# Conditioned transformer block: sparse and latent attention, then a squared-ReLU MLP

A Trainium2 kernel in Tile, and a series of changes to it. Each change is traced through the code, then its result is given.

The kernel holds the input as eight `[128, 512]` tiles `xt`, with features on partitions and tokens along the free dimension. `Stats` sums squares on ScalarE and VectorE, and `rstd` reduces them over partitions with TensorE matmuls; `ada_dot` computes the conditioning columns from `cb`, the row `crow` repeated in all partitions. Most projections split weights and activations into high and low parts and use three matmuls per product, through weight tags `w_raw`, `w_hi` and `w_lo` with 4, 3 and 3 slots. Attention follows the step list `ORDER`, then come the output projection and four groups of the MLP, with the tail of the `w_out` projection and of the last group run in two token halves. Tile places the semaphores from the reads and writes of each tile, gives a tile a slot of its tag at its first write, and frees the slot after its last access.

## The inputs

The reference program's inputs, by name, type and shape:

~~~text
x: float32 [1, 512, 1024]
c: float32 [1, 1024]
w_ada: float32 [1, 1024, 6144]
b_ada: float32 [1, 6144]
g_mix: float32 [1, 1024]
w_in: float32 [1, 1024, 4024]
pe_ck: float32 [1, 32, 64]
w_ck1: float32 [1, 2048, 256]
w_ck2: float32 [1, 256, 64]
pe_cv: float32 [1, 32, 64]
w_cv1: float32 [1, 2048, 256]
w_cv2: float32 [1, 256, 64]
g_cq: float32 [1, 384]
w_uq: float32 [1, 384, 768]
g_ckv: float32 [1, 256]
w_uk: float32 [1, 256, 512]
w_uv: float32 [1, 256, 512]
w_o_nsa: float32 [1, 512, 1024]
w_o_mla: float32 [1, 512, 1024]
w_out: float32 [1, 1024, 1024]
g_mlp: float32 [1, 1024]
w_fc1: float32 [1, 1024, 4096]
w_fc2: float32 [1, 4096, 1024]
g_final: float32 [1024]
~~~

## The kernel

This version passes the check below.

~~~python
from contextlib import ExitStack
import numpy as np
import concourse.bass as bass
import concourse.tile as tile
from concourse import mybir
from concourse._compat import with_exitstack
F32 = mybir.dt.float32
F32R = mybir.dt.float32r
BF16 = mybir.dt.bfloat16
AF = mybir.ActivationFunctionType
ALU = mybir.AluOpType
PSUM = bass.MemoryType.PSUM
P = 128
S = 512
D = 1024
KT = D // P
NQ = S // P
ALL = slice(0, S)
HALVES = (slice(0, S // 2), slice(S // 2, S))
NSA_SCALE = 64 ** -0.5
MLA_SCALE = 96 ** -0.5
EPS = 1e-6
BIG = 1e30
C_BADA, C_GMIX, C_GMLP, C_GFIN, C_GCQ, C_GCKV, C_END = 0, 48, 56, 64, 72, 75, 77
PB = dict(acc=2, s=2, t=2, o=1, m=1)
NB = dict(raw=4, hi=3, lo=3, p=5, pT=3, qst=2, tmp=5, N=20)
CB0 = 2
NH1 = 4
NH2 = 4
NPRE = 4
FAR = 2
EV = "va"
NA = ["-"]
ORDER = "s0 f0 f1 t0 t1 s1 v0 h c s2 v1 w0 w1 q s3 v2 w2 k p v3 w3 a0 b0 a1 b1 m0 a2 b2 m1 a3 b3 m2 m3 g16"
@with_exitstack
def block_kernel(ctx: ExitStack, tc: tile.TileContext, d):
    nc = tc.nc
    sb = ctx.enter_context(tc.tile_pool(name="sb", bufs=1))
    ps = ctx.enter_context(tc.tile_pool(name="ps", bufs=1, space=PSUM))
    def psum(tag):
        bufs = PB[tag]
        return ps.tile([P, S], F32, name="ps_" + tag, tag=tag, bufs=bufs)
    def slot(tag, bufs):
        def get(name, dt=F32):
            return sb.tile([P, S], dt, name=name, tag=tag, bufs=bufs)
        return get
    big_a = slot("A", 16)
    big_x = slot("X", 8)
    big_n = slot("N", NB["N"])
    small_c = slot("C", 3)
    def tmp(name):
        return sb.tile([P, S], F32, name=name, tag="tmp", bufs=NB["tmp"])
    def f(ap):
        return ap.bitcast(F32)
    def wtile(shape=(P, 1024)):
        return sb.tile(list(shape), F32, name="w_raw", tag="w_raw", bufs=NB["raw"])
    start = ExitStack()
    start.enter_context(tc.manual_schedule())
    cols = sb.tile([P, C_END], F32, name="cols")
    nc.gpsimd.dma_start(cols, d["cols"])
    ident = sb.tile([P, P], F32, name="ident")
    nc.gpsimd.dma_start(ident, d["ident"])
    xt = [big_x(f"x{k}") for k in range(KT)]
    crow = sb.tile([P, 2, S], F32, name="crow", tag="kk", bufs=4)[0:1].rearrange("p a b -> p (a b)")
    nc.scalar.dma_start(crow, d["crow"])
    for k in range(KT):
        nc.sync.dma_start(xt[k], d["xT"][k])
    cb = sb.tile([P, D], F32, name="cb", tag="cb")
    ones = sb.tile([P, P], F32, name="ones")
    nc.vector.memset(ones, 1.0)
    epsc = sb.tile([P, 1], F32, name="epsc")
    nc.vector.memset(epsc, EPS)
    nc.scalar.activation(epsc, epsc, AF.Sqrt)
    nc.vector.memset(epsc, EPS)
    mod = sb.tile([P, 48], F32, name="mod")
    modb = sb.tile([P, 48], F32, name="modb")
    amix = sb.tile([P, KT], F32, name="amix")
    amlp = sb.tile([P, KT], F32, name="amlp")
    def ada_dot(col, early=False):
        if early:
            w = sb.tile([P, 1280], F32, name="w_ada", tag="p", bufs=NB["p"])[:, 0:D]
        else:
            w = wtile()
        nc.sync.dma_start(w, d["w_ada"][col])
        junk = sb.tile([P, D], BF16, name="junk", tag="pT", bufs=NB["pT"])
        nc.vector.scalar_tensor_tensor(junk, w, 1.0, cb, op0=ALU.mult, op1=ALU.mult,
                                       accum_out=mod[:, col:col + 1])
    badd = sb.tile([P, 16], F32, name="badd")
    def scale_col(out, col, k, g):
        nc.vector.scalar_tensor_tensor(out[:, k:k + 1], mod[:, col:col + 1], badd[:, (k if g == C_GMIX else 8 + k):(k if g == C_GMIX else 8 + k) + 1],
                                       cols[:, g + k:g + k + 1], op0=ALU.add, op1=ALU.mult)
    def bias_col(col, n=1, scale=None):
        nc.vector.tensor_tensor(modb[:, col:col + n], mod[:, col:col + n],
                                cols[:, C_BADA + col:C_BADA + col + n], op=ALU.add)
    class Stats:
        def __init__(self, n):
            self.n, self.k, self.done = n, 0, {}
        def add(self, src, join=False, tok=ALL):
            sq = tmp("sq")[:, tok]
            nc.scalar.activation(sq, src[:, tok], AF.Square)
            if tok is ALL:
                self.k += 1
                k = self.k
                self.parts = self.put(k, getattr(self, "parts", []), sq, join)
            else:
                k = self.done.get(tok.start, (self.k, None))[0] + 1
                old = self.done[tok.start][1] if tok.start in self.done else [a[:, tok] for a in self.parts]
                self.done[tok.start] = (k, self.put(k, old, sq, join))
        def put(self, k, parts, sq, join):
            if k == 1:
                return [sq]
            if k < self.n - 1 or join:
                nc.vector.tensor_add(sq, parts[0], sq)
                return [sq]
            return parts + [sq]
        def rstd(self, tag="m", tag2="m", tok=ALL):
            pc = psum(tag)
            parts = self.parts if tok is ALL else self.done[tok.start][1]
            NQ = (tok.stop - tok.start) // P
            for j, a in enumerate(parts):
                for i in range(NQ):
                    nc.tensor.matmul(pc[:, i:i + 1], a[:, i * P:(i + 1) * P], ones[:, 0:1],
                                     start=(j == 0 and i == 0), stop=(j == len(parts) - 1), skip_group_check=True)
            s = sb.tile([P, 4], F32, name="rs_s", tag="rs_s", bufs=2)[:, :NQ]
            nc.scalar.activation(s, pc[:, :NQ], AF.Sqrt, bias=epsc, scale=1.0 / (self.n * P))
            v = sb.tile([P, 4], F32, name="rs_v", tag="rs_v", bufs=2)[:, :NQ]
            nc.vector.tensor_scalar(v, pc[:, :NQ], 0.5 / (self.n * P), 0.5 * EPS, op0=ALU.mult, op1=ALU.add)
            r = sb.tile([P, 4], F32, name="rs_r", tag="rs_r", bufs=2)[:, :NQ]
            nc.vector.reciprocal(r, s)
            nc.vector.tensor_tensor(v, v, r, op=ALU.mult)
            nc.vector.scalar_tensor_tensor(s, s, 0.5, v, op0=ALU.mult, op1=ALU.add)
            nc.vector.reciprocal(r, s)
            pb = psum(tag2)
            for i in range(NQ):
                nc.tensor.transpose(pb[:, i * P:(i + 1) * P], r[:, i:i + 1].to_broadcast([P, P]), ident)
            return pb[:, :NQ * P]
    def wsplit(src, shape, far=False):
        n = int(np.prod(shape))
        raw = wtile()
        nc.sync.dma_start(raw[:, :n], src)
        if far:
            hi = sb.tile([P, 1280], F32R, name="wp_hi", tag="p", bufs=NB["p"])
            lo = sb.tile([P, 1280], F32R, name="wp_lo", tag="p", bufs=NB["p"])
        else:
            hi = sb.tile([P, 1024], F32R, name="w_hi", tag="w_hi", bufs=NB["hi"])
            lo = sb.tile([P, 1024], F32R, name="w_lo", tag="w_lo", bufs=NB["lo"])
        with tc.high_priority():
            nc.scalar.activation(hi[:, :n], raw[:, :n], AF.Copy)
            nc.vector.tensor_tensor(lo[:, :n], raw[:, :n], f(hi[:, :n]), op=ALU.subtract)
        pat = "p (a b) -> p a b" if len(shape) == 2 else "p (a b c) -> p a b c"
        kw = dict(zip("abc", shape))
        return hi[:, :n].rearrange(pat, **kw), lo[:, :n].rearrange(pat, **kw)
    def split(name, src, get):
        hi = get(name + "h", F32R)
        lo = get(name + "l", F32R)
        nc.scalar.activation(hi, src, AF.Copy)
        nc.vector.tensor_tensor(lo, src, f(hi), op=ALU.subtract)
        return hi, lo
    def mm3(out, w, x, first, last):
        nc.tensor.matmul(out, w[0], x[0], start=first, stop=False)
        nc.tensor.matmul(out, w[0], x[1], start=False, stop=False)
        nc.tensor.matmul(out, w[1], x[0], start=False, stop=last)
    def dense(out, unit, rhs, tok=ALL):
        hi, lo = unit
        n = len(rhs)
        for k in range(n):
            mm3(out[:, tok], (hi[:, k], lo[:, k]), (rhs[k][0][:, tok], rhs[k][1][:, tok]), k == 0, k == n - 1)
    for j, c0 in enumerate((0, 24)):
        nc.vector.tensor_scalar(badd[:, 8 * j:8 * j + 8],
                                cols[:, C_BADA + c0:C_BADA + c0 + 16].rearrange("p (k two) -> p k two", two=2)[:, :, 0],
                                1.0, None, op0=ALU.add)
    st0 = Stats(KT)
    warm = psum("s")
    for k in range(KT):
        st0.add(xt[k])
        if k < 4:
            nc.tensor.matmul(warm, ones, xt[k], start=True, stop=True)
        if k in (CB0, CB0 + 1):
            half = slice(S * (k - CB0), S * (k - CB0) + S)
            pc = psum("t")
            nc.tensor.matmul(pc, ones[0:1], crow[:, half], start=True, stop=True)
            nc.scalar.activation(cb[:, half], pc, AF.Copy)
    rb = st0.rstd("m", "o")
    ada_dot(0, True)
    NG0 = 7
    g0_ps = [psum(t) for t in ("acc", "acc", "s", "s", "t", "t", "m")]
    h = []
    NW = NG0 * P
    for k in range(KT):
        if k:
            ada_dot(2 * k, True)
        scale_col(amix, 2 * k, k, C_GMIX)
        ada_dot(2 * k + 1, True)
        bias_col(2 * k + 1)
        raw = wtile()
        nc.sync.dma_start(raw[:, :NW], d["w_g0"][k])
        a_k = amix[:, k:k + 1]
        shc = modb[:, 2 * k + 1:2 * k + 2]
        hh = big_a(f"hh{k}", F32R)
        hl = big_a(f"hl{k}", F32R)
        whi = sb.tile([P, 1024], F32R, name="w_hi", tag="w_hi", bufs=NB["hi"])
        wlo = sb.tile([P, 1024], F32R, name="w_lo", tag="w_lo", bufs=NB["lo"])
        nc.scalar.activation(whi[:, :NW], raw[:, :NW], AF.Copy)
        if k == 0:
            nc.vector.scalar_tensor_tensor(xt[k], xt[k], a_k, rb, op0=ALU.mult, op1=ALU.mult)
            nc.scalar.activation(hh, xt[k], AF.Identity, bias=shc)
            nc.vector.tensor_tensor(wlo[:, :NW], raw[:, :NW], f(whi[:, :NW]), op=ALU.subtract)
            nc.vector.scalar_tensor_tensor(hl, xt[k], shc, f(hh), op0=ALU.add, op1=ALU.subtract)
            rstd_b = tmp("rstd_sb")
            nc.scalar.activation(rstd_b, rb, AF.Copy)
        else:
            nc.gpsimd.tensor_tensor(xt[k], xt[k], rstd_b, op=ALU.mult)
            nc.scalar.activation(hh, xt[k], AF.Identity, bias=shc, scale=a_k)
            nc.vector.tensor_tensor(wlo[:, :NW], raw[:, :NW], f(whi[:, :NW]), op=ALU.subtract)
            nc.vector.tensor_scalar(xt[k], xt[k], a_k, shc, op0=ALU.mult, op1=ALU.add)
            nc.vector.tensor_tensor(hl, xt[k], f(hh), op=ALU.subtract)
        h.append((hh, hl))
        for w, v in ((whi, hh), (wlo, hh), (whi, hl)):
            for n in range(NG0):
                nc.tensor.matmul(g0_ps[n], w[:, n * P:(n + 1) * P], v, start=(k == 0 and w is whi and v is hh),
                                 stop=(k == KT - 1 and v is hl))
    start.close()
    distm = big_n("distm")
    nc.sync.dma_start(distm, d["distm"])
    kt_rope = tmp("kt_rope")
    nc.sync.dma_start(kt_rope[0:64], d["kt_rope"])
    pe2 = sb.tile([P, 2, 16], F32, name="pe2")
    nc.sync.dma_start(pe2, d["pe2"])
    kh = [sb.tile([P, 2, S], F32R, name=f"kh{g}", tag="kk", bufs=4) for g in range(2)]
    kl = [sb.tile([P, 2, S], F32R, name=f"kl{g}", tag="kk", bufs=4) for g in range(2)]
    def split_keys(br, pz):
        for g in range(2):
            r = slice(64 * g, 64 * g + 64)
            for o in (slice(0, 64), slice(64, P)):
                nc.scalar.activation(kh[g][o, br], pz[r], AF.Copy)
            for o in (slice(0, 64), slice(64, P)):
                nc.vector.tensor_tensor(kl[g][o, br], pz[r], f(kh[g][o, br]), op=ALU.subtract)
    qn = []
    for j in range(4):
        t = big_n(f"qn{j}")
        evac_q = nc.scalar.activation(t, g0_ps[j], AF.Copy, scale=-NSA_SCALE)
        qn.append(t)
        if j == 0:
            split_keys(0, g0_ps[4])
            split_keys(1, g0_ps[5])
    krs = big_n("krs")
    nc.vector.tensor_tensor(krs[0:64], g0_ps[6][0:64], kt_rope[0:64], op=ALU.mult)
    zg = tmp("zg")
    nc.vector.tensor_copy(zg[64:96], g0_ps[6][64:96])
    rsel = sb.tile([64, P], F32, name="rsel", tag="rep", bufs=2)
    nc.sync.dma_start(rsel, d["rsel"])
    pk = psum("m")
    nc.tensor.matmul(pk, rsel, krs[0:64], start=True, stop=True)
    krot = krs
    nc.vector.tensor_copy(krot, pk)
    gates = sb.tile([P, NQ, 24], F32, name="gates")
    pg = psum("m")
    for i in range(NQ):
        nc.tensor.transpose(pg[:, i * 32:i * 32 + 32], zg[64:96, i * P:(i + 1) * P], ident[64:96, 64:96])
    nc.scalar.activation(gates, pg[:, :NQ * 32].rearrange("p (i c) -> p i c", c=32)[:, :, 0:24],
                         AF.Tanh, scale=0.5)
    nc.vector.tensor_scalar(gates, gates, 0.5, 0.5, op0=ALU.mult, op1=ALU.add)
    def z_unit(u):
        w = wsplit(d["w_z"][u], (KT, P))
        pz = psum("acc")
        dense(pz, w, h)
        return pz
    vt = []
    def v_tiles(br):
        pz = z_unit(2 + br)
        zv = tmp("zv")
        nc.scalar.activation(zv, pz, AF.Copy)
        pt = psum("m")
        for kb in range(NQ):
            nc.tensor.transpose(pt[:, kb * P:(kb + 1) * P], zv[:, kb * P:(kb + 1) * P], ident)
        v = big_n(f"v{br}")
        nc.vector.tensor_copy(v, pt)
        vt.append(v)
    def soft(pp, n, bias, scale, o, nm, sm):
        nc.vector.tensor_tensor_reduce(out=o, in0=pp, in1=bias[:, S - n:S], scale=scale, scalar=3e38,
                                       op0=ALU.add, op1=ALU.min, accum_out=nm)
        nc.scalar.activation(o, o, AF.Exp, bias=nm, scale=-1.0, accum_out=sm)
    def p_tile():
        pt = sb.tile([P, 1280], F32, name="p", tag="p", bufs=NB["p"])
        aps, off = [], 0
        for i in range(NQ):
            aps.append(pt[:, off:off + P * (i + 1)])
            off += P * (i + 1)
        nm = sb.tile([P, NQ], F32, name="nm", tag="nm", bufs=8)
        sm = sb.tile([P, NQ], F32, name="sm", tag="sm", bufs=8)
        return aps, nm, sm
    def normalise(aps, sm, gate):
        r = sb.tile([P, NQ], F32, name="rc", tag="rc", bufs=8)
        nc.vector.reciprocal(r, sm)
        if gate is not None:
            nc.vector.tensor_tensor(r, r, gate, op=ALU.mult)
        pat = NA[norm_n[0] % len(NA)]
        norm_n[0] += 1
        for i in range(NQ):
            if str(i) in pat:
                nc.scalar.activation(aps[i], aps[i], AF.Copy, scale=r[:, i:i + 1])
            else:
                nc.vector.tensor_scalar(aps[i], aps[i], r[:, i:i + 1], None, op0=ALU.mult)
    evac_n = [0]
    norm_n = [0]
    def evac(dst, src):
        evac_n[0] += 1
        if EV[evac_n[0] % len(EV)] == "a":
            nc.scalar.activation(dst, src, AF.Copy)
        else:
            nc.vector.tensor_copy(dst, src)
    def p_transposed(aps):
        out = [None] * NQ
        for grp in ((0,), (1, 3), (2,)):
            pp = psum("t")
            off = 0
            pos = []
            for kb in grp:
                pos.append(off)
                for i in range(kb, NQ):
                    nc.tensor.transpose(pp[:, off:off + P], aps[i][:, kb * P:(kb + 1) * P], ident)
                    off += P
            t = sb.tile([P, S], F32, name="pT", tag="pT", bufs=NB["pT"])
            evac(t[:, :off], pp[:, :off])
            for kb, o in zip(grp, pos):
                out[kb] = t[:, o:o + (NQ - kb) * P]
        return out
    def flat_tiles(b):
        pz = z_unit(b)
        cz = [tmp(f"cz{g}") for g in range(2)]
        for g in range(2):
            r = slice(64 * g, 64 * g + 64)
            nc.scalar.activation(cz[g][0:64], pz[r], AF.Copy)
            nc.scalar.activation(cz[g][64:128, 0:S - 1], pz[r, 1:S], AF.Copy)
        out = []
        for half in range(2):
            fl = big_n(f"flat{b}{half}").rearrange("p (m g b) -> p m g b", m=8, g=2)
            nc.gpsimd.memset(fl[:, :, :, 31:32], 0.0)
            for g in range(2):
                src = cz[g][:, 16 * half:16 * half + 496].rearrange("p (b m two) -> p m b two", b=31, two=2)
                nc.vector.tensor_tensor(fl[:, :, g, 0:31], src[:, :, :, 0],
                                        pe2[:, b, 8 * half:8 * half + 8, None].to_broadcast([P, 8, 31]),
                                        op=ALU.add)
            out.append(fl)
        return out
    w2 = sb.tile([P, 2, 2, 64], F32, name="w2")
    kcp = sb.tile([P, 64], F32, name="kcp")
    vcp = big_n("vcp").rearrange("p (r c) -> p r c", r=4)
    hid = {}
    def hidden(fk, fv):
        nc.sync.dma_start(w2, d["w_c2"])
        ph = psum("m")
        for u in range(8):
            raw = wtile((P, 2, 2, 256))
            nc.sync.dma_start(raw, d["w_c1"][u])
            for mm in range(2):
                m = 2 * u + mm
                for b, fl in enumerate((fk, fv)):
                    nc.tensor.matmul(ph[64 * b:64 * b + 64, 0:256],
                                     fl[m // 8][:, m % 8].rearrange("p g b -> p (g b)"), raw[:, b, mm],
                                     start=(m == 0), stop=(m == 15), skip_group_check=True)
        th = sb.tile([P, 256], F32, name="th", tag="th")
        nc.scalar.activation(th, ph[:, 0:256], AF.Tanh, scale=0.5)
        nc.vector.scalar_tensor_tensor(th, th, 1.0, ph[:, 0:256], op0=ALU.add, op1=ALU.mult)
        pt = psum("m")
        for n in range(2):
            nc.tensor.transpose(pt[:, n * P:(n + 1) * P], th[:, n * P:(n + 1) * P], ident)
        hd = sb.tile([P, 2, 2, 2, 32], F32, name="hd", tag="hd")
        nc.vector.tensor_copy(hd.rearrange("p n k g b -> p (n k g b)"), pt[:, 0:256])
        pk = psum("m")
        for g in range(2):
            for n in range(2):
                nc.tensor.matmul(pk[64 * g:64 * g + 64, 0:32], w2[:, 0, n], hd[:, n, 0, g],
                                 start=(n == 0), stop=(n == 1), skip_group_check=True)
        nc.gpsimd.memset(kcp, 0.0)
        for g in range(2):
            nc.scalar.activation(kcp[64 * g:64 * g + 64, 32 * g:32 * g + 32], pk[64 * g:64 * g + 64, 0:32],
                                 AF.Copy, scale=0.5)
        pv = psum("m")
        nc.gpsimd.memset(vcp, 0.0)
        for g in range(2):
            for n in range(2):
                rep = sb.tile([P, 4, 32], F32, name="rep", tag="rep", bufs=2)
                nc.gpsimd.tensor_copy(rep, hd[:, n, 1, g, :][:, None, :].to_broadcast([P, 4, 32]))
                nc.tensor.matmul(pv[:, 64 * g:64 * g + 64], rep.rearrange("p r b -> p (r b)"),
                                 w2[:, 1, n], start=(g == 0 and n == 0), stop=(n == 1),
                                 skip_group_check=True)
        for r in range(4):
            nc.vector.tensor_scalar(vcp[32 * r:32 * r + 32, r], pv[32 * r:32 * r + 32, 0:P], 0.5, None,
                                    op0=ALU.mult)
    pct = [None, None]
    def cmp_softmax():
        dc = [big_n(f"biasc{i}") for i in range(2)]
        for i in range(2):
            nc.sync.dma_start(dc[i], d["biasc"][i])
        for g in range(2):
            pct[g] = big_n(f"pct{g}")
        for ii in range(2):
            pp = psum("m")
            for i2 in range(2):
                i = 2 * ii + i2
                for hl in range(4):
                    c0 = 256 * i2 + 64 * hl
                    nc.tensor.matmul(pp[:, c0:c0 + 64], qn[hl][:, i * P:(i + 1) * P], kcp,
                                     start=(c0 == 0), stop=True, skip_group_check=True)
            s2 = dc[ii]
            s_ = s2.rearrange("p (r b) -> p r b", b=32)
            nc.vector.tensor_tensor(s2, pp, s2, op=ALU.add)
            m = sb.tile([P, 16], F32, name="mc", tag="mc", bufs=2)
            nc.vector.tensor_reduce(m, s_, op=ALU.min, axis=mybir.AxisListType.X)
            nc.vector.tensor_scalar(m, m, 1e20, None, op0=ALU.min)
            nc.vector.tensor_tensor(s_, s_, m[:, :, None].to_broadcast([P, 16, 32]), op=ALU.subtract)
            nc.scalar.activation(s2, s2, AF.Exp, scale=-1.0)
            sm = sb.tile([P, 16], F32, name="smc", tag="smc", bufs=2)
            nc.vector.tensor_reduce(sm, s_, op=ALU.add, axis=mybir.AxisListType.X)
            nc.vector.tensor_scalar(sm, sm, 1e-30, None, op0=ALU.max)
            nc.vector.reciprocal(sm, sm)
            nc.vector.tensor_tensor(sm.rearrange("p (i hl g) -> p i hl g", i=2, g=2),
                                    sm.rearrange("p (i hl g) -> p i hl g", i=2, g=2),
                                    gates[:, 2 * ii:2 * ii + 2, 0:8].rearrange("p i (g hl) -> p i hl g", g=2),
                                    op=ALU.mult)
            pc = tmp("pc")
            for g in range(2):
                o = pc[:, 256 * g:256 * g + 256].rearrange("p (i hl b) -> p i hl b", i=2, hl=4)
                nc.vector.tensor_tensor(
                    o, s2.rearrange("p (i hl g b) -> p i hl g b", i=2, hl=4, g=2)[:, :, :, g],
                    sm.rearrange("p (i hl g) -> p i hl g", i=2, g=2)[:, :, :, g, None].to_broadcast([P, 2, 4, 32]),
                    op=ALU.mult)
            pt = psum("m")
            for a in range(4):
                nc.tensor.transpose(pt[:, a * P:(a + 1) * P], pc[:, a * P:(a + 1) * P], ident)
            for g in range(2):
                nc.vector.tensor_copy(pct[g][:, 256 * ii:256 * ii + 256], pt[:, 256 * g:256 * g + 256])
    def cmp_values(hl):
        po = psum("m")
        for g in range(2):
            nc.tensor.matmul(po[64 * g:64 * g + 64, :], vcp[:, hl, 64 * g:64 * g + 64], pct[g],
                             start=True, stop=True, skip_group_check=True)
        nc.vector.tensor_tensor(o_sp[hl], o_sp[hl], po, op=ALU.add)
    o_sp = [None] * 8
    def nsa_scores(hl):
        out = []
        for g in range(2):
            h_ = 4 * g + hl
            up = 2.0 ** (h_ + 1)
            q = sb.tile([P, S], F32R, name="qst", tag="qst", bufs=NB["qst"])
            r = slice(64 * g, 64 * g + 64)
            o = slice(64 * (1 - g), 64 * (1 - g) + 64)
            nc.scalar.activation(q[r], qn[hl][r], AF.Copy, scale=up)
            nc.vector.scalar_tensor_tensor(q[o], qn[hl][r], up, f(q[r]), op0=ALU.mult, op1=ALU.subtract)
            pts = [p_tile() for _ in range(2)]
            for i in range(NQ):
                n = P * (i + 1)
                lhs = q[:, i * P:(i + 1) * P]
                if 2 * n <= S:
                    pp = psum("s")
                    po = pp[:, :2 * n].rearrange("p (b n) -> p b n", b=2)
                    nc.tensor.matmul(po, lhs, kh[g][:, :, :n], start=True, stop=False)
                    nc.tensor.matmul(po, lhs, kl[g][:, :, :n], start=False, stop=True)
                    srcs = [po[:, br] for br in range(2)]
                else:
                    srcs = []
                    for br in range(2):
                        pp = psum("s")
                        nc.tensor.matmul(pp[:, :n], lhs, kh[g][:, br, :n], start=True, stop=False)
                        nc.tensor.matmul(pp[:, :n], lhs, kl[g][:, br, :n], start=False, stop=True)
                        srcs.append(pp[:, :n])
                for br in range(2):
                    aps, nm, sm = pts[br]
                    soft(srcs[br], n, distm, 1.0 / up, aps[i], nm[:, i:i + 1], sm[:, i:i + 1])
            for br in range(2):
                aps, nm, sm = pts[br]
                normalise(aps, sm, gates[:, :, 8 * (br + 1) + h_])
                out.append(aps)
        return out
    def nsa_values(hl, sc):
        po = psum("o")
        for br in range(2):
            tr = [p_transposed(sc[2 * g + br]) for g in range(2)]
            for kb in range(NQ):
                for g in range(2):
                    nc.tensor.matmul(po[64 * g:64 * g + 64, kb * P:],
                                     vt[br][:, kb * P + 64 * g:kb * P + 64 * g + 64], tr[g][kb],
                                     start=(br == 0 and kb == 0), stop=(br == 1 and kb == 3), skip_group_check=True)
        o_sp[hl] = big_x(f"o{hl}")
        evac(o_sp[hl], po)
    zq, cq, ckv = [], [], []
    def latent(u0, n, gcol, name):
        stt = Stats(n)
        zs = []
        for j in range(n):
            pz = z_unit(u0 + j)
            t = tmp(f"{name}z{j}")
            nc.scalar.activation(t, pz, AF.Copy)
            stt.add(pz)
            zs.append(t)
        rb = stt.rstd()
        out = []
        for j in range(n):
            z_ = zs[j]
            nc.vector.scalar_tensor_tensor(z_, z_, cols[:, gcol + j:gcol + j + 1], rb,
                                           op0=ALU.mult, op1=ALU.mult)
            out.append(split(f"{name}{j}", z_, big_n))
        return out
    maskm = []
    qt_rope = []
    vm = []
    def mla_prep():
        maskm.append(small_c("maskm"))
        nc.sync.dma_start(maskm[0], d["maskm"])
        for e in range(2):
            qt_rope.append(small_c(f"qt_rope{e}"))
            nc.sync.dma_start(qt_rope[e], d["qt_rope"][e])
        wv = wsplit(d["w_uv"], (2, S))
        for kb in range(NQ):
            pv = psum("acc")
            sl = slice(kb * P, (kb + 1) * P)
            for k in range(2):
                mm3(pv, (ckv[k][0][:, sl], ckv[k][1][:, sl]), (wv[0][:, k], wv[1][:, k]), k == 0, k == 1)
            t = big_n(f"vm{kb}")
            evac(t, pv)
            vm.append(t)
    def mla_qk(j):
        whi, wlo = wsplit(d["w_uqk"][j], (8, P))
        pk = psum("acc")
        dense(pk, (whi[:, 6:8], wlo[:, 6:8]), ckv)
        kt_ = sb.tile([P, 2, S], F32, name="km", tag="kk", bufs=4)
        for e in range(2):
            t = kt_[:, e]
            r = slice(64 * e, 64 * e + 64)
            o = slice(64 * (1 - e), 64 * (1 - e) + 64)
            evac(t[r], pk[r])
            nc.gpsimd.tensor_copy(t[o], krot[o])
        qt_ = sb.tile([P, 2, S], F32, name="qm", tag="kk", bufs=4)
        for e in range(2):
            pq = psum("acc")
            dense(pq, (whi[:, 3 * e:3 * e + 3], wlo[:, 3 * e:3 * e + 3]), cq)
            nc.vector.tensor_tensor(qt_[:, e], pq, qt_rope[e], op=ALU.mult)
        return qt_, kt_
    def mla_scores(j, qk):
        out = []
        for e in range(2):
            aps, nm, sm = p_tile()
            for i in range(NQ):
                n = P * (i + 1)
                pp = psum("s")
                nc.tensor.matmul(pp[:, :n], qk[0][:, e, i * P:(i + 1) * P], qk[1][:, e, :n],
                                 start=True, stop=True)
                soft(pp[:, :n], n, maskm[0], 1.0, aps[i], nm[:, i:i + 1], sm[:, i:i + 1])
            normalise(aps, sm, None)
            out.append(aps)
        return out
    def mla_values(j, sc):
        po = psum("o")
        tr = [p_transposed(a) for a in sc]
        for kb in range(NQ):
            for e in range(2):
                hd_ = 2 * j + e
                nc.tensor.matmul(po[64 * e:64 * e + 64, kb * P:], vm[kb][:, 64 * hd_:64 * hd_ + 64],
                                 tr[e][kb], start=(kb == 0), stop=(kb == 3), skip_group_check=True)
        o_sp[4 + j] = big_x(f"om{j}")
        evac(o_sp[4 + j], po)
    tab = {}
    def gate_unit(i):
        pz = z_unit(9 + i)
        t = big_n(f"tab{i}")
        nc.scalar.activation(t, pz, AF.Tanh, scale=0.5)
        tab[i] = t
    gcol = {}
    def ada_late(u):
        for r in range(2):
            ada_dot(2 * u + r)
        bias_col(2 * u, 2)
    GTA, SCM, GTM = 16, 24, 40
    sc = {}
    gi = [0]
    def fill(n):
        for _ in range(n):
            if gi[0] < 16:
                gate_unit(gi[0])
                if 8 + gi[0] < 24:
                    ada_late(8 + gi[0])
                gi[0] += 1
    mqk, msc, lat = {}, {}, {}
    for step in ORDER.split():
        op, a = step[0], int(step[1:] or 0)
        if op == "s":
            sc[a] = nsa_scores(a)
        elif op == "v":
            nsa_values(a, sc[a])
        elif op == "f":
            lat["f", a] = flat_tiles(a)
        elif op == "t":
            v_tiles(a)
        elif op == "h":
            hidden(lat["f", 0], lat["f", 1])
        elif op == "q":
            cq = latent(4, 3, C_GCQ, "cq")
        elif op == "k":
            ckv = latent(7, 2, C_GCKV, "ckv")
        elif op == "c":
            cmp_softmax()
        elif op == "w":
            cmp_values(a)
        elif op == "p":
            mla_prep()
        elif op == "a":
            mqk[a] = mla_qk(a)
        elif op == "b":
            msc[a] = mla_scores(a, mqk[a])
        elif op == "m":
            mla_values(a, msc[a])
        elif op == "g":
            fill(a)
    oh = []
    for i in range(8):
        if i < 4:
            t = sb.tile([P, 1280], F32R, name="ohl", tag="p", bufs=NB["p"])[:, 0:1024].rearrange("p (a b) -> p a b", a=2)
        else:
            t = sb.tile([P, 2, S], F32R, name="ohl", tag="kk", bufs=4)
        nc.scalar.activation(t[:, 0], o_sp[i], AF.Copy)
        nc.vector.tensor_tensor(t[:, 1], o_sp[i], f(t[:, 0]), op=ALU.subtract)
        oh.append((t[:, 0], t[:, 1]))
    o_sp = oh
    xt = [big_x(f"xr{k}") for k in range(KT)]
    for k in range(KT):
        nc.sync.dma_start(xt[k], d["xT"][k])
    nc.vector.tensor_scalar(modb[:, GTA:GTA + 8], modb[:, GTA:GTA + 8], 0.5, None, op0=ALU.mult)
    y = []
    for n in range(KT):
        w = wsplit(d["w_o"][n], (KT, P))
        pa = psum("acc")
        dense(pa, (w[0][:, 0:4], w[1][:, 0:4]), o_sp[0:4])
        pb = psum("s")
        dense(pb, (w[0][:, 4:8], w[1][:, 4:8]), o_sp[4:8])
        ta = tmp("ya")
        nc.vector.scalar_tensor_tensor(ta, tab[n], 1.0, pa, op0=ALU.add, op1=ALU.mult)
        tb = tmp("yb")
        nc.vector.scalar_tensor_tensor(tb, tab[8 + n], 1.0, pb, op0=ALU.add, op1=ALU.mult)
        nc.gpsimd.tensor_tensor(tb, ta, tb, op=ALU.add)
        y.append(split(f"y{n}", tb, big_a))
    st1 = Stats(KT)
    def out_tile(n, pa, tok):
        nc.vector.scalar_tensor_tensor(xt[n][:, tok], pa[:, tok], modb[:, GTA + n:GTA + n + 1], xt[n][:, tok],
                                       op0=ALU.mult, op1=ALU.add)
        st1.add(xt[n], tok=tok)
    for n in range(KT - NH1):
        w = wsplit(d["w_out"][n], (KT, P))
        pa = psum("acc")
        dense(pa, w, y)
        out_tile(n, pa, ALL)
    for k in range(KT):
        scale_col(amlp, SCM + 2 * k, k, C_GMLP)
    h2 = [(big_a(f"h2h{k}", F32R), big_a(f"h2l{k}", F32R)) for k in range(KT)]
    ws = [wsplit(d["w_out"][n], (KT, P), n < KT - 2) for n in range(KT - NH1, KT)]
    for hf, tok in enumerate(HALVES):
        for n, w in zip(range(KT - NH1, KT), ws):
            pa = psum("acc")
            dense(pa, w, y, tok)
            out_tile(n, pa, tok)
        rb = st1.rstd("m", "o", tok)
        for k in range(KT):
            shc = modb[:, SCM + 2 * k + 1:SCM + 2 * k + 2]
            hh, hl = h2[k][0][:, tok], h2[k][1][:, tok]
            u = tmp("hu")[:, tok]
            nc.vector.scalar_tensor_tensor(u, xt[k][:, tok], amlp[:, k:k + 1], rb, op0=ALU.mult, op1=ALU.mult)
            nc.scalar.activation(hh, u, AF.Identity, bias=shc)
            nc.vector.scalar_tensor_tensor(hl, u, shc, f(hh), op0=ALU.add, op1=ALU.subtract)
    st2 = Stats(KT)
    def mlp_out(n, pa, tok, last):
        nc.vector.scalar_tensor_tensor(xt[n][:, tok], pa[:, tok], modb[:, GTM + n:GTM + n + 1], xt[n][:, tok],
                                       op0=ALU.mult, op1=ALU.add)
        if last:
            st2.add(xt[n], tok=tok)
            nc.scalar.activation(xt[n][:, tok], xt[n][:, tok], AF.Copy, scale=cols[:, C_GFIN + n:C_GFIN + n + 1])
    for qq in range(4):
        us = []
        pre = {}
        if qq == 0:
            ws = [wsplit(d["w_fc1"][n], (KT, P), n < FAR) for n in range(NPRE)]
            pre = {n: psum(("acc", "acc", "s", "s")[n]) for n in range(NPRE)}
            for tok in HALVES:
                for k in range(KT):
                    for n in range(NPRE):
                        mm3(pre[n][:, tok], (ws[n][0][:, k], ws[n][1][:, k]),
                            (h2[k][0][:, tok], h2[k][1][:, tok]), k == 0, k == KT - 1)
        for n in range(8):
            if n in pre:
                pa = pre[n]
            else:
                w = wsplit(d["w_fc1"][8 * qq + n], (KT, P))
                pa = psum("acc")
                dense(pa, w, h2)
            r = tmp("relu")
            nc.scalar.activation(r, pa, AF.Relu)
            hh = big_n(f"uh{n}", F32R)
            hl = big_n(f"ul{n}", F32R)
            nc.scalar.activation(hh, r, AF.Square)
            r2 = tmp("relu2")
            nc.gpsimd.tensor_tensor(r2, r, r, op=ALU.mult)
            nc.vector.tensor_tensor(hl, r2, f(hh), op=ALU.subtract)
            us.append((hh, hl))
        nf = KT - NH2 if qq == 3 else KT
        for n in range(nf):
            w = wsplit(d["w_fc2"][qq, n], (KT, P))
            pa = psum("s")
            dense(pa, w, us)
            mlp_out(n, pa, ALL, qq == 3)
    ws = [wsplit(d["w_fc2"][3, n], (KT, P), n < KT - 2) for n in range(nf, KT)]
    for hf, tok in enumerate(HALVES):
        for n, w in zip(range(nf, KT), ws):
            pa = psum("s")
            dense(pa, w, us, tok)
            mlp_out(n, pa, tok, True)
        rb = st2.rstd("m", "o", tok)
        k = 0
        for m in (1, 2, 2, 2, 1):
            o = sb.tile([P, 2, S // 2], F32, name=f"out{k}", tag="A", bufs=16)
            for j in range(m):
                nc.vector.tensor_tensor(o[:, j], xt[k + j][:, tok], rb, op=ALU.mult)
            nc.sync.dma_start(d["out"][k:k + m, :, tok].rearrange("k p t -> p k t"), o[:, :m])
            k += m
def _consts():
    f4 = np.float32
    p = np.arange(P)[:, None]
    j = np.arange(S)[None, :] - (S - P)
    dist = (p - j).astype(f4)
    distm = np.where(dist >= 0, dist, f4(BIG)).astype(f4)
    maskm = np.where(dist >= 0, f4(0), f4(BIG)).astype(f4)
    biasc = np.full((P, NQ, 4, 2, 32), BIG, f4)
    b = np.arange(31)
    for i in range(NQ):
        t = i * P + np.arange(P)
        dc = (t[:, None] - (16 * b[None, :] + 31)).astype(f4)
        for g in range(2):
            for hl in range(4):
                sl = f4(2.0 ** -(4 * g + hl + 1))
                biasc[:, i, hl, g, :31] = np.where(dc >= 0, sl * dc, f4(BIG))
    inv = (f4(10000.0) ** (-np.arange(16, dtype=f4) / f4(16))).astype(f4)
    ang = (np.arange(S, dtype=f4)[None, :] * inv[:, None]).astype(f4)
    cos, sin = np.cos(ang).astype(f4), np.sin(ang).astype(f4)
    c32 = np.concatenate([cos, cos])
    s32 = np.concatenate([-sin, sin])
    kt = np.concatenate([c32, s32])
    sc = f4(-MLA_SCALE)
    nope = np.full((64, S), sc, f4)
    qt = np.stack([np.concatenate([nope, sc * kt]), np.concatenate([sc * kt, nope])]).astype(f4)
    rsel = np.zeros((64, P), f4)
    for a in range(64):
        for m in range(P):
            if a % 32 == m % 32:
                rsel[a, m] = 1.0
    return dict(ident=np.eye(P, dtype=f4), distm=distm, maskm=maskm, biasc=np.ascontiguousarray(biasc.reshape(P, 2, 512).transpose(1, 0, 2)),
                kt_rope=kt, qt_rope=qt, rsel=rsel)
def _prep(inp):
    a = {k: np.asarray(v) for k, v in inp.items()}
    asc = np.ascontiguousarray
    out = _consts()
    out["xT"] = asc(a["x"][0].T).reshape(KT, P, S)
    out["crow"] = asc(a["c"])
    order = []
    for k in range(KT):
        order += [8 + k, k]
    order += [16 + k for k in range(KT)]
    for k in range(KT):
        order += [32 + k, 24 + k]
    order += [40 + k for k in range(KT)]
    wa = a["w_ada"][0].T.reshape(48, P, D)[order]
    out["w_ada"] = asc(wa)
    ba = a["b_ada"][0].reshape(48, P)[order]
    out["cols"] = asc(np.concatenate([
        ba.T, a["g_mix"][0].reshape(8, P).T, a["g_mlp"][0].reshape(8, P).T, a["g_final"].reshape(8, P).T,
        a["g_cq"][0].reshape(3, P).T, a["g_ckv"][0].reshape(2, P).T], axis=1))
    wi = a["w_in"][0]
    cuts = np.cumsum([0, 512, 128, 128, 128, 128, 128, 128, 24, 384, 256, 32, 1024, 1024])
    q, kc, vc, ks, vs, kw, vw, zg, qd, kvd, kr, ga, gb = [wi[:, cuts[i]:cuts[i + 1]] for i in range(13)]
    tiles = []
    for jj in range(4):
        tiles.append(np.concatenate([q[:, 64 * jj:64 * jj + 64], q[:, 256 + 64 * jj:256 + 64 * jj + 64]], 1))
    krs = np.concatenate([kr[:, 16:32], kr[:, 0:16]], 1)
    misc = np.concatenate([kr, krs, zg, np.zeros((D, 40), np.float32)], 1)
    tiles += [ks, kw, misc]
    out["w_g0"] = asc(np.concatenate(tiles, 1).reshape(KT, P, 7 * P))
    rest = np.concatenate([kc, vc, vs, vw, qd, kvd, ga, gb], 1)
    def units(w):
        k, n = w.shape
        return asc(w.reshape(k // P, P, n // P, P).transpose(2, 1, 0, 3))
    out["w_z"] = units(rest).reshape(-1, P, KT * P)
    pe = np.stack([a["pe_ck"][0], a["pe_cv"][0]])
    out["pe2"] = asc(pe.reshape(2, 16, 128).transpose(2, 0, 1))
    c1 = np.stack([a["w_ck1"][0], a["w_cv1"][0]])
    out["w_c1"] = asc(c1.reshape(2, 8, 2, P, 256).transpose(1, 3, 0, 2, 4))
    c2 = np.stack([a["w_ck2"][0], a["w_cv2"][0]])
    out["w_c2"] = asc(c2.reshape(2, 2, P, 64).transpose(2, 0, 1, 3))
    uq = a["w_uq"][0].reshape(384, 8, 96)
    nope, rope = uq[:, :, :64], uq[:, :, 64:]
    swap = np.concatenate([rope[:, :, 16:], rope[:, :, :16]], 2)
    even = np.concatenate([nope, rope, swap], 2)
    odd = np.concatenate([rope, swap, nope], 2)
    uq2 = np.stack([even[:, 0::2], odd[:, 1::2]], 2)
    uq3 = uq2.reshape(3, P, 4, 2, P).transpose(2, 1, 3, 0, 4).reshape(4, P, 768)
    uk = a["w_uk"][0].reshape(2, P, 4, P).transpose(2, 1, 0, 3).reshape(4, P, 256)
    out["w_uqk"] = asc(np.concatenate([uq3, uk], 2))
    out["w_uv"] = asc(a["w_uv"][0].reshape(2, P, 512).transpose(1, 0, 2)).reshape(P, 1024)
    on = a["w_o_nsa"][0].reshape(2, 4, 64, D).transpose(1, 0, 2, 3).reshape(512, D)
    out["w_o"] = units(np.concatenate([on, a["w_o_mla"][0]], 0)).reshape(-1, P, 1024)
    out["w_out"] = units(a["w_out"][0]).reshape(-1, P, 1024)
    out["w_fc1"] = units(a["w_fc1"][0]).reshape(-1, P, 1024)
    f2 = a["w_fc2"][0].reshape(4, KT, P, KT, P)
    out["w_fc2"] = asc(f2.transpose(0, 3, 2, 1, 4)).reshape(4, KT, P, 1024)
    return out
def kernel(**inputs):
    import concourse.bacc as bacc
    from concourse.bass_utils import run_bass_kernel_spmd
    arrays = _prep(inputs)
    nc = bacc.Bacc("TRN2", target_bir_lowering=False, num_devices=1)
    d = {}
    for name, a in arrays.items():
        d[name] = nc.dram_tensor(f"in_{name}_dram", a.shape, mybir.dt.from_np(a.dtype),
                                 kind="ExternalInput").ap()
    d["out"] = nc.dram_tensor("out_0_dram", (KT, P, S), F32, kind="ExternalOutput").ap()
    with tile.TileContext(nc) as tc:
        block_kernel(tc, d)
    r = run_bass_kernel_spmd(nc, [{f"in_{k}_dram": v for k, v in arrays.items()}], core_ids=[0])
    o = np.asarray(r.results[0]["out_0_dram"])
    return np.ascontiguousarray(o.reshape(D, S).T)[None]
~~~

## The check

Each version is built for the chip and then run in the instruction-level simulator with its race detector on. The run must end, and the outputs must be finite and agree with the reference within bounds. A version can fail by a data race (a PSUM bank conflict among them), a semaphore race, a deadlock, NaN or inf, wrong values, a read of memory that it has not written, or a refusal by the build. The simulator fills memory that was never written with NaN and refuses most reads of bytes that still belong to an earlier tile. Tile gives a tile its slot at its first write; tiles of one tag take their slots in the order in which the code first writes them, while other ready work may be reordered; a deadlock over slots is found when the kernel is built.

## Change 1, to the kernel above

~~~diff
--- before.py
+++ after.py
@@ -24,11 +24,9 @@
 C_BADA, C_GMIX, C_GMLP, C_GFIN, C_GCQ, C_GCKV, C_END = 0, 48, 56, 64, 72, 75, 77
 PB = dict(acc=2, s=2, t=2, o=1, m=1)
 NB = dict(raw=4, hi=3, lo=3, p=5, pT=3, qst=2, tmp=5, N=20)
-CB0 = 2
 NH1 = 4
 NH2 = 4
-NPRE = 4
-FAR = 2
+NPRE = 3
 EV = "va"
 NA = ["-"]
 ORDER = "s0 f0 f1 t0 t1 s1 v0 h c s2 v1 w0 w1 q s3 v2 w2 k p v3 w3 a0 b0 a1 b1 m0 a2 b2 m1 a3 b3 m2 m3 g16"
@@ -61,11 +59,10 @@
     ident = sb.tile([P, P], F32, name="ident")
     nc.gpsimd.dma_start(ident, d["ident"])
     xt = [big_x(f"x{k}") for k in range(KT)]
-    crow = sb.tile([P, 2, S], F32, name="crow", tag="kk", bufs=4)[0:1].rearrange("p a b -> p (a b)")
-    nc.scalar.dma_start(crow, d["crow"])
     for k in range(KT):
         nc.sync.dma_start(xt[k], d["xT"][k])
     cb = sb.tile([P, D], F32, name="cb", tag="cb")
+    nc.sync.dma_start(cb, d["crow"].to_broadcast([P, D]))
     ones = sb.tile([P, P], F32, name="ones")
     nc.vector.memset(ones, 1.0)
     epsc = sb.tile([P, 1], F32, name="epsc")
@@ -109,7 +106,7 @@
         def put(self, k, parts, sq, join):
             if k == 1:
                 return [sq]
-            if k < self.n - 1 or join:
+            if k < self.n or join:
                 nc.vector.tensor_add(sq, parts[0], sq)
                 return [sq]
             return parts + [sq]
@@ -172,16 +169,13 @@
     st0 = Stats(KT)
     warm = psum("s")
     for k in range(KT):
-        st0.add(xt[k])
-        if k < 4:
+        st0.add(xt[k], k == KT - 1)
+        if k < 6:
             nc.tensor.matmul(warm, ones, xt[k], start=True, stop=True)
-        if k in (CB0, CB0 + 1):
-            half = slice(S * (k - CB0), S * (k - CB0) + S)
-            pc = psum("t")
-            nc.tensor.matmul(pc, ones[0:1], crow[:, half], start=True, stop=True)
-            nc.scalar.activation(cb[:, half], pc, AF.Copy)
+    ada_dot(0, True)
     rb = st0.rstd("m", "o")
-    ada_dot(0, True)
+    rstd_b = tmp("rstd_sb")
+    nc.scalar.activation(rstd_b, rb, AF.Copy)
     NG0 = 7
     g0_ps = [psum(t) for t in ("acc", "acc", "s", "s", "t", "t", "m")]
     h = []
@@ -206,8 +200,6 @@
             nc.scalar.activation(hh, xt[k], AF.Identity, bias=shc)
             nc.vector.tensor_tensor(wlo[:, :NW], raw[:, :NW], f(whi[:, :NW]), op=ALU.subtract)
             nc.vector.scalar_tensor_tensor(hl, xt[k], shc, f(hh), op0=ALU.add, op1=ALU.subtract)
-            rstd_b = tmp("rstd_sb")
-            nc.scalar.activation(rstd_b, rb, AF.Copy)
         else:
             nc.gpsimd.tensor_tensor(xt[k], xt[k], rstd_b, op=ALU.mult)
             nc.scalar.activation(hh, xt[k], AF.Identity, bias=shc, scale=a_k)
@@ -677,7 +669,7 @@
         us = []
         pre = {}
         if qq == 0:
-            ws = [wsplit(d["w_fc1"][n], (KT, P), n < FAR) for n in range(NPRE)]
+            ws = [wsplit(d["w_fc1"][n], (KT, P)) for n in range(NPRE)]
             pre = {n: psum(("acc", "acc", "s", "s")[n]) for n in range(NPRE)}
             for tok in HALVES:
                 for k in range(KT):
@@ -713,13 +705,10 @@
             dense(pa, w, us, tok)
             mlp_out(n, pa, tok, True)
         rb = st2.rstd("m", "o", tok)
-        k = 0
-        for m in (1, 2, 2, 2, 1):
-            o = sb.tile([P, 2, S // 2], F32, name=f"out{k}", tag="A", bufs=16)
-            for j in range(m):
-                nc.vector.tensor_tensor(o[:, j], xt[k + j][:, tok], rb, op=ALU.mult)
-            nc.sync.dma_start(d["out"][k:k + m, :, tok].rearrange("k p t -> p k t"), o[:, :m])
-            k += m
+        for k in range(KT):
+            o = tmp(f"out{k}")[:, tok]
+            nc.vector.tensor_tensor(o, xt[k][:, tok], rb, op=ALU.mult)
+            nc.sync.dma_start(d["out"][k][:, tok], o)
 def _consts():
     f4 = np.float32
     p = np.arange(P)[:, None]
~~~

The change fills `cb` by a broadcast DMA, merges squares later in `put`, joins the last one in `st0`, moves `ada_dot(0, True)` and the `rstd_b` copy earlier, preloads three near `w_fc1` units, and stores outputs from `tmp` tiles. Two things are to be checked: whether `parts` still accounts for every square when `rstd` reads it, and whether three `w_hi`/`w_lo` slots serve the preload without a circular wait.

With `k < self.n or join` and `n` = 8, adds 2 to 7 each run `nc.vector.tensor_add(sq, parts[0], sq)` on a one-entry list, so `parts[0]` always holds everything so far. The eighth `st0.add` has `join` set and folds in the last square. `st1` and `st2` end on `parts + [sq]`, seven squares and one, and `latent` with `n` of 3 or 2 also ends on two tiles. `rstd` sums over every entry of `parts`, so all squares count.

`w_out` units 6 and 7 hold two of the three `w_hi` and `w_lo` slots until their second-half matmuls. Those need `y` and `acc` banks, which the first instruction of `out_tile` frees. `w_fc1` units 0, 1 and 2 then fill the three slots. Their 2 x 8 x 3 `mm3` calls read these units and `h2` and write banks `acc`, `acc`, `s`; nothing there waits for unit 3, which takes a slot they free.

The `cb` load writes 128 rows, and Tile orders `ada_dot` behind it. Each `out` tile in `tmp` is freed by its own store.

Verdict: it passes the check.

Result: the version passed the check.

## Change 2, to the kernel above

~~~diff
--- before.py
+++ after.py
@@ -700,26 +700,25 @@
             nc.gpsimd.tensor_tensor(r2, r, r, op=ALU.mult)
             nc.vector.tensor_tensor(hl, r2, f(hh), op=ALU.subtract)
             us.append((hh, hl))
-        nf = KT - NH2 if qq == 3 else KT
-        for n in range(nf):
+        for n in range(8):
             w = wsplit(d["w_fc2"][qq, n], (KT, P))
             pa = psum("s")
             dense(pa, w, us)
-            mlp_out(n, pa, ALL, qq == 3)
-    ws = [wsplit(d["w_fc2"][3, n], (KT, P), n < KT - 2) for n in range(nf, KT)]
-    for hf, tok in enumerate(HALVES):
-        for n, w in zip(range(nf, KT), ws):
-            pa = psum("s")
-            dense(pa, w, us, tok)
-            mlp_out(n, pa, tok, True)
-        rb = st2.rstd("m", "o", tok)
-        k = 0
-        for m in (1, 2, 2, 2, 1):
-            o = sb.tile([P, 2, S // 2], F32, name=f"out{k}", tag="A", bufs=16)
-            for j in range(m):
-                nc.vector.tensor_tensor(o[:, j], xt[k + j][:, tok], rb, op=ALU.mult)
-            nc.sync.dma_start(d["out"][k:k + m, :, tok].rearrange("k p t -> p k t"), o[:, :m])
-            k += m
+            nc.vector.scalar_tensor_tensor(xt[n], pa, modb[:, GTM + n:GTM + n + 1], xt[n],
+                                           op0=ALU.mult, op1=ALU.add)
+            if qq == 3:
+                st2.add(xt[n])
+                nc.scalar.activation(xt[n], xt[n], AF.Copy, scale=cols[:, C_GFIN + n:C_GFIN + n + 1])
+    rb = st2.rstd("m", "o")
+    rs = tmp("rs")
+    nc.scalar.activation(rs, rb, AF.Copy)
+    for k in (1, 0, 2, 3, 5, 4, 6, 7):
+        o = big_n(f"out{k}")
+        if k in (1, 5):
+            nc.gpsimd.tensor_tensor(o, xt[k], rs, op=ALU.mult)
+        else:
+            nc.vector.tensor_tensor(o, xt[k], rb, op=ALU.mult)
+        nc.sync.dma_start(d["out"][k], o)
 def _consts():
     f4 = np.float32
     p = np.arange(P)[:, None]
~~~

The change runs the last `w_fc2` group over whole rows instead of token halves, takes one `st2.rstd`, and writes eight full output tiles from tag `N`, two of them on GpSimd from the copy `rs`. Two things are to be checked: whether the `out` tiles get `N` slots only after the `uh`/`ul` tiles there are finished with, and whether `st2.add` squares each `xt[n]` before the `C_GFIN` scaling.

Tag `N` has 20 slots, and the last group's `us` holds 16 tiles. Every `dense(pa, w, us)` for `n` = 0 to 7 reads all 16. An `out` tile is first written by a product with `rb` or `rs`. Those come from `st2.rstd`, which needs eight `st2.add` calls, and each of these reads an `xt[n]` computed from that `pa`. The reads of `us` are therefore finished before any `out` tile asks for a slot, and eight tiles fit in 20 slots.

In the loop `st2.add(xt[n])` issues the Square, and the `C_GFIN` Copy then writes `xt[n]` in place. Both run on ScalarE, whose queue the Trainium skill's PSUM page calls strict FIFO, and Tile tracks the write after the read. The squares are unscaled.

`put` merges adds 2 to 6 and appends 7 and 8, and `rstd` sums all three tiles. With `rs` they use four of five `tmp` slots. GpSimd reads `rs` in SBUF, not PSUM, and the eight values of `k` store each output tile once.

Verdict: it passes the check.

Result: the version passed the check.

## Change 3, to the kernel above

~~~diff
--- before.py
+++ after.py
@@ -24,7 +24,6 @@
 C_BADA, C_GMIX, C_GMLP, C_GFIN, C_GCQ, C_GCKV, C_END = 0, 48, 56, 64, 72, 75, 77
 PB = dict(acc=2, s=2, t=2, o=1, m=1)
 NB = dict(raw=4, hi=3, lo=3, p=5, pT=3, qst=2, tmp=5, N=20)
-CB0 = 2
 NH1 = 4
 NH2 = 4
 NPRE = 4
@@ -61,11 +60,10 @@
     ident = sb.tile([P, P], F32, name="ident")
     nc.gpsimd.dma_start(ident, d["ident"])
     xt = [big_x(f"x{k}") for k in range(KT)]
-    crow = sb.tile([P, 2, S], F32, name="crow", tag="kk", bufs=4)[0:1].rearrange("p a b -> p (a b)")
-    nc.scalar.dma_start(crow, d["crow"])
     for k in range(KT):
         nc.sync.dma_start(xt[k], d["xT"][k])
     cb = sb.tile([P, D], F32, name="cb", tag="cb")
+    nc.sync.dma_start(cb, d["crow"].to_broadcast([P, D]))
     ones = sb.tile([P, P], F32, name="ones")
     nc.vector.memset(ones, 1.0)
     epsc = sb.tile([P, 1], F32, name="epsc")
@@ -172,16 +170,13 @@
     st0 = Stats(KT)
     warm = psum("s")
     for k in range(KT):
-        st0.add(xt[k])
-        if k < 4:
+        st0.add(xt[k], k == KT - 1)
+        if k < 6:
             nc.tensor.matmul(warm, ones, xt[k], start=True, stop=True)
-        if k in (CB0, CB0 + 1):
-            half = slice(S * (k - CB0), S * (k - CB0) + S)
-            pc = psum("t")
-            nc.tensor.matmul(pc, ones[0:1], crow[:, half], start=True, stop=True)
-            nc.scalar.activation(cb[:, half], pc, AF.Copy)
+    ada_dot(0, True)
     rb = st0.rstd("m", "o")
-    ada_dot(0, True)
+    rstd_b = tmp("rstd_sb")
+    nc.scalar.activation(rstd_b, rb, AF.Copy)
     NG0 = 7
     g0_ps = [psum(t) for t in ("acc", "acc", "s", "s", "t", "t", "m")]
     h = []
@@ -206,8 +201,6 @@
             nc.scalar.activation(hh, xt[k], AF.Identity, bias=shc)
             nc.vector.tensor_tensor(wlo[:, :NW], raw[:, :NW], f(whi[:, :NW]), op=ALU.subtract)
             nc.vector.scalar_tensor_tensor(hl, xt[k], shc, f(hh), op0=ALU.add, op1=ALU.subtract)
-            rstd_b = tmp("rstd_sb")
-            nc.scalar.activation(rstd_b, rb, AF.Copy)
         else:
             nc.gpsimd.tensor_tensor(xt[k], xt[k], rstd_b, op=ALU.mult)
             nc.scalar.activation(hh, xt[k], AF.Identity, bias=shc, scale=a_k)
~~~

The change fills `cb` by a broadcast DMA from `crow` instead of by matmuls, passes `join` on the last `st0.add`, and moves `ada_dot(0, True)` and the `rstd_b` copy earlier. Two things are to be checked: whether `cb` holds the row in all 128 partitions before `ada_dot` reads it, and whether the tile that `put` returns at the last `add` contains the squares of all eight `xt` tiles.

`nc.sync.dma_start(cb, d["crow"].to_broadcast([P, D]))` writes 128 rows of 1024 elements, each from the same source row. The Trainium skill's DMA page allows a source to repeat. `ada_dot` reads `cb` in a VectorE instruction, and Tile makes that read wait for the load. `cb` is complete when read.

`st0` has `n` = 8. Adds 2 to 6 satisfy `if k < self.n - 1 or join:` and leave one tile holding six squares. At add 7 the test is 7 < 7 and `join` is false, so `put` returns `parts + [sq]`: the six-square sum and the square of `xt[6]`. At add 8 `join` is true, so `nc.vector.tensor_add(sq, parts[0], sq)` adds only the six-square sum, and `return [sq]` drops `parts[1]`.

`rstd` thus sums seven tiles, 896 features, but divides by `self.n * P` = 1024. For features of like size the sum is 7/8 of the true one, and the reciprocal root is too large by sqrt(8/7), about 1.07. It scales every `xt[k]`, so queries, keys, values and gates are all computed from a wrong, finite `h`.

Verdict: it gives wrong values.

Result: the version gave wrong values.

~~~text
output 0 (1, 512, 1024): relative error 1.963e-01 (under 2e-2 is asked for); farthest at (0, 451, 681): 2.0181543827056885 for -1.4341834783554077
~~~
